# A change to a kernel

A Trainium2 kernel in Tile. Each change is traced through the code before it is run; then its result is given, and at the end why.

## The inputs

From the reference program:

~~~python
D_MODEL = 1024
BATCH = 1
SEQ = 512
DEPTH = 1
CHUNK = 64
MAX_STREAM_CHUNKS = 64
POOL_WINDOWS = (2, 4, 8, 16)
POOL_GROUPS = len(POOL_WINDOWS)
D_POOL = D_MODEL // 2
POOL_GW = D_POOL // POOL_GROUPS
D_CONV = D_MODEL // 2
CONV_WIDTH = 31
N_HEADS = 8
QK_NOPE = 64
QK_ROPE = 32
V_HEAD = 64
Q_LORA = 384
KV_LORA = 256
ROPE_THETA = 10000.0
Q_BLOCK = 128
N_BRANCH = 3
OFF_CONV = D_POOL
OFF_Q = OFF_CONV + 2 * D_CONV
OFF_KV = OFF_Q + Q_LORA
OFF_KR = OFF_KV + KV_LORA
OFF_GATE = OFF_KR + QK_ROPE
D_IN = OFF_GATE + N_BRANCH * D_MODEL
IN_SPLITS = (OFF_CONV, OFF_Q, OFF_KV, OFF_KR, OFF_GATE)
N_EXPERTS = 16
N_GROUPS = 4
EXPERTS_PER_GROUP = N_EXPERTS // N_GROUPS
TOPK_GROUPS = 1
TOP_K = 2
D_EXPERT = 512
MOE_BLOCK = 128
D_PLE = 256
DEEPNORM_ALPHA = (2 * DEPTH) ** 0.25
DEEPNORM_BETA = (8 * DEPTH) ** -0.25
LN_EPS = 1e-5
RMS_EPS = 1e-6
kernel_name = 'hybrid_pool_conv_mla_moe_deepnorm'
~~~

The reference program's inputs, by name, type and shape:

~~~text
x: float32 [1, 512, 1024]
p: float32 [1, 1, 512, 256]
positions: int32 [1, 512]
ln_in_g: float32 [1024]
ln_in_b: float32 [1024]
w_in: float32 [1, 1024, 5280]
b_gate: float32 [1, 3, 1024]
pool_w: float32 [1, 4, 128, 128]
pool_scale: float32 [1, 512]
pool_proj: float32 [1, 512, 1024]
conv_dw: float32 [1, 31, 512]
conv_b: float32 [1, 512]
conv_ln_g: float32 [1, 512]
conv_ln_b: float32 [1, 512]
conv_proj: float32 [1, 512, 1024]
q_norm_g: float32 [1, 384]
w_uq: float32 [1, 384, 768]
kv_norm_g: float32 [1, 256]
w_ukv: float32 [1, 256, 1024]
mla_proj: float32 [1, 512, 1024]
w_out: float32 [1, 1024, 1024]
ln1_g: float32 [1, 1024]
ln1_b: float32 [1, 1024]
w_router: float32 [1024, 16]
router_bias: float32 [16]
exp_w_up: float32 [1, 16, 1024, 1024]
exp_w_down: float32 [1, 16, 512, 1024]
ple_proj: float32 [1, 256, 1024]
ple_gate: float32 [1, 1024, 1024]
ln2_g: float32 [1, 1024]
ln2_b: float32 [1, 1024]
~~~

## The kernel

This version passes the check below. Parts that the changes do not touch are left out, as marked.

~~~python
import itertools
import math
from contextlib import ExitStack
import concourse.bass as bass
import concourse.tile as tile
from concourse import mybir
from concourse._compat import with_exitstack
from concourse.masks import make_identity
F32 = mybir.dt.float32
F32R = mybir.dt.float32r
BF = mybir.dt.bfloat16
I32 = mybir.dt.int32
AF = mybir.ActivationFunctionType
OP = mybir.AluOpType
AX = mybir.AxisListType
PSUM = bass.MemoryType.PSUM
DRAM = bass.MemoryType.DRAM
P = 128
T = 512
D = 1024
KD = D // P
NT = T // P
NH = 8
E = 16
F = 512
CW = 31
ALPHA = 2.0 ** 0.25
LN_EPS = 1e-5
RMS_EPS = 1e-6
OFF_CONV = 512
OFF_Q = 1536
OFF_GATE = 2208
D_IN = 5280
SCALE = 96 ** -0.5
NEG = -1e30
PLO = (0, 240, 502, 764, 1024)
NU = 12
NV = 11
NR = 8
NS = 6
NX = 3
PLE_AT = (1, 3)
NR3 = 7
def sl(i, n=P):
    return slice(i * n, (i + 1) * n)
@with_exitstack
def trunk_kernel(ctx: ExitStack, tc: tile.TileContext, a, out, dbg=None):
    nc = tc.nc
    dbg = dbg or {}
    def pool(stack, name, side="left", **kw):
        return stack.enter_context(tc.tile_pool(name=name, bufs=1, side=side, reuse_waits="tile", **kw))
    const = pool(ctx, "const")
    small = pool(ctx, "small")
    ring = pool(ctx, "ring")
    psum = pool(ctx, "psum", space=PSUM)
    dram = pool(ctx, "dram", space=DRAM)
    mix, mrg, late, late2 = ExitStack(), ExitStack(), ExitStack(), ExitStack()
    pers = pool(ctx, "pers")
    gen = pool(mix, "gen")
    right = pool(mrg, "right", side="right")
    h_d = dram.tile([T, D], F32, name="h_d")
    h1_d = dram.tile([T, D], F32, name="h1_d")
    mg_d = dram.tile([D, T], F32, name="mg_d")
    th_d = dram.tile([D, T], F32, name="th_d")
    acc_d = dram.tile([T + P, D], F32, name="acc_d")
    def unit(name, shape, dt=F32R):
        return gen.tile([P] + list(shape), dt, name=name, tag="u", bufs=NU)
    def punit(name, shape, dt=F32R):
        return pers.tile([P] + list(shape), dt, name=name, tag="v", bufs=NV)
    def runit(name, shape, dt=F32R):
        return right.tile([P] + list(shape), dt, name=name, tag="r", bufs=NR)
    def wide(name, n=T, dt=F32):
        return gen.tile([P, n], dt, name=name, tag="s", bufs=NS)
    def keep2k(name, n=T, dt=F32):
        return gen.tile([P, n], dt, name=name, tag="zc", bufs=6)
    def tiny(name, n, bufs=3, dt=F32):
        return small.tile([P, n], dt, name=name, bufs=bufs)
    def acc(name):
        return psum.tile([P, 512], F32, name=name, tag="acc", bufs=4)
    def trp(name, dt=F32):
        return psum.tile([P, 512], dt, name=name, tag="tr", bufs=2)
    def rows(v, i0, n):
        return bass.AP(tensor=v.tensor, offset=v.offset + i0 * P, ap=[[P, n], [1, P]])
    def bcast(v, off, n):
        return bass.AP(tensor=v.tensor, offset=v.offset + off, ap=[[0, P], [1, n]])
    def tok(v, tt, n, w):
        return bass.AP(tensor=v.tensor, offset=v.offset + tt * P * w, ap=[[w, P], [1, n]])
    def wsrc(v, off, ld, nk, ncol):
        return bass.AP(tensor=v.tensor, offset=v.offset + off, ap=[[ld, P], [P * ld, nk], [1, ncol]])
    def split(raw, hi, lo, scale=None):
        if scale is None:
            nc.scalar.activation(hi, raw, AF.Copy)
            nc.vector.tensor_tensor(out=lo, in0=raw, in1=hi.bitcast(F32), op=OP.subtract)
        else:
            nc.scalar.activation(hi, raw, AF.Copy, scale=scale)
            nc.vector.scalar_tensor_tensor(out=lo, in0=raw, scalar=scale, in1=hi.bitcast(F32),
                                           op0=OP.mult, op1=OP.subtract)
    def mm3(o, lhs, rhs, first, last):
        nc.tensor.matmul(o, lhs[0], rhs[0], start=first, stop=False)
        nc.tensor.matmul(o, lhs[0], rhs[1], start=False, stop=False)
        nc.tensor.matmul(o, lhs[1], rhs[0], start=False, stop=last)
    ALL = slice(None)
    def pair(hl, *idx):
        return hl[0][idx], hl[1][idx]
    chunks = []
    ready = {}
    def want(key, name, off, ld, nk, ncol, alloc=None, gains=None):
        chunks.append((key, name, off, ld, nk, ncol, alloc, gains))
    def ring_hl(nk, ncol):
        return [ring.tile([P, nk, ncol], F32R, name=n, tag=n, bufs=3) for n in ("whi", "wlo")]
    raws = []
    raw_limit = [0]
    emitted = [0]
    def raw_tile(key, shape):
        if key[0] in ("wo", "pg", "pp"):
            return punit("raw", shape, F32)
        return gen.tile([P] + shape, F32, name="raw", tag="raw", bufs=3)
    def emit_raw():
        key, name, off, ld, nk, ncol = chunks[len(raws)][:6]
        if key[:2] == ("pg", 0):
            raw = punit("raw", [nk, E + ncol], F32)
            nc.sync.dma_start(raw[:, :, :E], wsrc(a["w_router"], key[2] * 4 * P * E, E, nk, E))
            nc.sync.dma_start(raw[:, :, E:], wsrc(a[name], off, ld, nk, ncol))
        else:
            raw = raw_tile(key, [nk, ncol])
            nc.sync.dma_start(raw, wsrc(a[name], off, ld, nk, ncol))
        raws.append(raw)
    def emit_chunk():
        i = emitted[0]
        emitted[0] += 1
        key, alloc, gains = chunks[i][0], chunks[i][6], chunks[i][7]
        while len(raws) <= i:
            emit_raw()
        raw = raws[i]
        nk, ncol = raw.shape[1:]
        hl = (alloc or ring_hl)(nk, ncol)
        if gains is None:
            split(raw, hl[0], hl[1])
        else:
            for k in range(nk):
                split(raw[:, k, :], hl[0][:, k, :], hl[1][:, k, :], vcol(*gains[k]))
        ready[key] = hl
    def take(key, ahead=2):
        i = next(i for i, c in enumerate(chunks) if c[0] == key)
        while emitted[0] < min(i + 1 + ahead, len(chunks)):
            emit_chunk()
        while len(raws) < min(i + 4, raw_limit[0]):
            emit_raw()
        return ready.pop(key)
    def junk(n):
        return gen.tile([P, D], BF, name="jk", tag="fa", bufs=1)[:, :n]
# ... lines 152 to 165 left out
    def layer_norm(x, g, b):
        nm, rs = layer_stats(x, D)
        nc.vector.scalar_tensor_tensor(out=x, in0=x, scalar=nm, in1=g, op0=OP.add, op1=OP.mult)
        nc.vector.scalar_tensor_tensor(out=x, in0=x, scalar=rs, in1=b, op0=OP.mult, op1=OP.add)
    def load_gb(g, b, alloc):
        r = []
        for n, v in (("lng", g), ("lnb", b)):
            t = alloc(n, [D], F32)
            nc.sync.dma_start(t, bcast(v, 0, D))
            r.append(t)
        return r
    def dump(name, tt, src):
        if name in dbg:
            nc.gpsimd.dma_start(dbg[name][sl(tt), :], src)
    xt = []
    def load_x(tt):
        x = punit("xt", [D], F32)
        nc.sync.dma_start(x, tok(a["x"], tt, D, D))
        xt.append(x)
    load_x(0)
    gb_in = load_gb(a["ln_in_g"], a["ln_in_b"], punit)
    for tt in range(1, NT):
        load_x(tt)
    ident = const.tile([P, P], F32, name="ident")
    make_identity(nc, ident)
    mhalf = const.tile([P, 8], F32, name="mhalf")
    nc.vector.memset(mhalf, -0.5)
    vr = gen.tile([64, P], F32, name="vr", tag="s", bufs=NS)
# ... lines 194 to 201 left out
    dwr = gen.tile([32, 512], F32, name="dwr", tag="s", bufs=NS)
    nc.scalar.dma_start(dwr[:CW, :], bass.AP(tensor=a["conv_dw"].tensor, offset=a["conv_dw"].offset,
                                              ap=[[512, CW], [1, 512]]))
    pos_i = small.tile([P, NT], I32, name="pos_i", bufs=1)
    nc.scalar.dma_start(pos_i, bass.AP(tensor=a["positions"].tensor, offset=a["positions"].offset,
                                       ap=[[1, P], [P, NT]]))
    for m in range(4):
        want(("ca", m), "w_in", OFF_CONV + P * m, D_IN, KD, P)
        want(("cg", m), "w_in", OFF_CONV + 512 + P * m, D_IN, KD, P)
    for q in range(4):
        want(("lq", q), "w_in", OFF_Q + 2 * q * P * D_IN, D_IN, 2, 384,
             alloc=lambda nk, nc_: [punit(f"wlq{s}", [nk, nc_]) for s in range(2)])
    for q in range(3):
        want(("lk", q), "w_in", OFF_Q + 384 + 3 * q * P * D_IN, D_IN, min(3, KD - 3 * q), 288,
             alloc=lambda nk, nc_: [runit(f"wlk{s}", [nk, nc_]) for s in range(2)])
    for m in range(4):
        want(("pu", m), "w_in", P * m, D_IN, KD, P)
    def want_qkv(hf):
        want(("uq", hf, 0), "w_uq", 384 * hf, 768, 2, 384, gains=[("q_norm_g", 0), ("q_norm_g", 1)])
        want(("uq", hf, 1), "w_uq", 384 * hf + 2 * P * 768, 768, 1, 384, gains=[("q_norm_g", 2)])
        want(("ukv", hf), "w_ukv", 512 * hf, D, 2, 512, gains=[("kv_norm_g", 0), ("kv_norm_g", 1)])
    def want_gates(br, proj):
        for m in range(KD):
            want(("gl", br, m), "w_in", OFF_GATE + br * D + P * m, D_IN, KD, P)
            if proj and m % 2 == 0:
                want(("pj", br, m // 2), proj, P * m, D, 4, 256)
# ... lines 228 to 232 left out
    want_gates(2, "mla_proj")
    for m in range(0, KD, 2):
        want(("pj", 1, m // 2), "conv_proj", P * m, D, 4, 256)
    for n in range(2):
        for q in range(4):
            want(("wo", n, q), "w_out", 2 * q * P * D + 512 * n, D, 2, 512,
                 alloc=(lambda nk, nc_: [res.tile([P, nk, nc_], F32R, name=f"wres{s}", bufs=1) for s in range(2)])
                 if (n, q) == (1, 3) else None)
    for q in range(4):
        if q == 2:
# ... lines 243 to 246 left out
    def new_T(name, alloc):
        return [[alloc(f"{name}{s}{q}", [2, T]) for q in range(KD // 2)] for s in range(2)]
    def kT_of(hl, k, cols):
        return hl[0][k // 2][:, k % 2, cols], hl[1][k // 2][:, k % 2, cols]
    def transpose_split(src, tt, hl):
        for q in range(4):
            pp = trp("tp")
            for k in range(2):
                nc.tensor.transpose(pp[:, sl(k)], src[:, sl(2 * q + k)], ident)
            split(pp[:, :256].rearrange("p (k c) -> p k c", k=2), hl[0][q][:, :, sl(tt)], hl[1][q][:, :, sl(tt)])
    hT = new_T("hT", unit)
    for tt in range(NT):
# ... lines 259 to 262 left out
    def w_in_tile(o, w, cols=ALL):
        for k in range(KD):
            mm3(o[:, cols], pair(w, ALL, k, ALL), kT_of(hT, k, cols), k == 0, k == KD - 1)
    vec = const.tile([P, nvec], F32, name="vec")
    pv = trp("pv")
    nc.tensor.transpose(pv[:, :nvec], vr[:nvec, :], ident[:nvec, :nvec])
    nc.vector.tensor_copy(vec, pv[:, :nvec])
    vhalf = const.tile([P, nvec], F32, name="vhalf")
    nc.vector.tensor_scalar(vhalf, vec, 0.5, None, op0=OP.mult)
    dw = const.tile([P, 4, 32], F32, name="dw")
# ... lines 273 to 277 left out
    def vcol(name, i, half=False):
        c = vo[name] + i
        return (vhalf if half else vec)[:, c:c + 1]
    zs = [keep2k(f"z{m}", CW - 1 + T) for m in range(4)]
    for z in zs:
# ... lines 283 to 289 left out
    def conv_tile(key):
        if key in first:
            return first[key][0]
        ps = acc("c1")
        w_in_tile(ps, take(key))
        return ps
    for m in range(4):
        pa = conv_tile(("ca", m))
        pg = conv_tile(("cg", m))
        th = wide("th")
        nc.scalar.activation(th, pg, AF.Tanh, scale=0.5)
        nc.vector.scalar_tensor_tensor(out=zs[m][:, CW - 1:], in0=th, scalar=1.0, in1=pa, op0=OP.add, op1=OP.mult)
    cvs = [None] * 4
    def taps():
        for m0 in (0, 2):
            for i in range(CW):
                for m in (m0, m0 + 1):
                    z = zs[m]
                    if i == 0:
                        cvs[m] = keep2k(f"cv{m}")
                        nc.vector.tensor_scalar(cvs[m], z[:, 0:T], dw[:, m, 0:1], vcol("conv_b", m),
                                                op0=OP.mult, op1=OP.add)
                    else:
                        nc.vector.scalar_tensor_tensor(out=cvs[m], in0=z[:, i:i + T], scalar=dw[:, m, i:i + 1],
                                                       in1=cvs[m], op0=OP.mult, op1=OP.add)
                    yield
    tap_it = taps()
    def tap(n):
        for _ in range(n):
            next(tap_it, None)
    def conv_norm():
        nrm = []
        for tt in range(NT):
# ... lines 323 to 327 left out
            nc.vector.tensor_tensor(out=nb, in0=nm, in1=rs, op=OP.mult)
            n = wide("cnrm")
            nc.scalar.activation(n, pp, AF.Identity, scale=rs, bias=nb)
            nrm.append(n)
        hl = [[unit(f"cvh{s}{q}", [2, T]) for q in range(2)] for s in range(2)]
        for m in range(4):
            pp = trp("cb")
            for tt in range(NT):
                nc.tensor.transpose(pp[:, sl(tt)], nrm[tt][:, sl(m)], ident)
            th = wide("th")
            nc.scalar.activation(th, pp, AF.Tanh, scale=vcol("conv_ln_g", m, True), bias=vcol("conv_ln_b", m, True))
            uh = wide("uh")
            nc.scalar.activation(uh, pp, AF.Identity, scale=vcol("conv_ln_g", m, True),
                                 bias=vcol("conv_ln_b", m, True))
# ... lines 342 to 344 left out
    posf = const.tile([P, NT], F32, name="posf")
    nc.vector.tensor_copy(posf, pos_i)
    invf = const.tile([P, 16], F32, name="invf")
    for j in range(16):
        nc.gpsimd.memset(invf[:, j:j + 1], float(10000.0 ** (-j / 16.0)))
    ang = const.tile([P, NT, 16], F32, name="ang")
    for tt in range(NT):
        nc.vector.tensor_scalar(ang[:, tt, :], invf, posf[:, tt:tt + 1], None, op0=OP.mult)
    cs = const.tile([P, 2, NT, 16], F32, name="cs")
# ... lines 354 to 357 left out
    for s, (turn, lag) in enumerate(((0.25, 0.5 * math.pi), (0.0, 0.0))):
        kk = small.tile([P, NT, 16], F32, name="kk", bufs=2)
        nc.vector.tensor_scalar(kk, ang, 1.0 / (2.0 * math.pi), turn, op0=OP.mult, op1=OP.add)
        nc.vector.tensor_scalar(kk, kk, magic, magic, op0=OP.add, op1=OP.subtract)
        rr = small.tile([P, NT, 16], F32, name="rr", bufs=2)
# ... lines 363 to 369 left out
    cos2 = const.tile([P, NT, 2, 16], F32, name="cos2")
    sin2 = const.tile([P, NT, 2, 16], F32, name="sin2")
# ... lines 372 to 375 left out
    def rope(o, x, tt, n):
        c = cos2[:, tt:tt + 1]
        s = sin2[:, tt:tt + 1]
        if n > 1:
            c = c.to_broadcast([P, n, 2, 16])
            s = s.to_broadcast([P, n, 2, 16])
        ta = small.tile([P, n, 2, 16], F32, name="ropea", tag=f"ropea{n}", bufs=2)
        tb = small.tile([P, n, 2, 16], F32, name="ropeb", tag=f"ropeb{n}", bufs=2)
        nc.vector.tensor_tensor(out=ta, in0=x, in1=c, op=OP.mult)
        nc.vector.tensor_tensor(out=tb, in0=x, in1=s, op=OP.mult)
        nc.vector.tensor_tensor(out=o[:, :, 0, :], in0=ta[:, :, 0, :], in1=tb[:, :, 1, :], op=OP.add)
        nc.vector.tensor_tensor(out=o[:, :, 1, :], in0=ta[:, :, 1, :], in1=tb[:, :, 0, :], op=OP.add)
    rcnt = const.tile([P, 16], F32, name="rcnt")
# ... lines 389 to 392 left out
    wlk = [take(("lk", q)) for q in range(3)]
    cT = [(unit if k < 4 else punit)(f"cT{k}", [2, T]) for k in range(5)]
    krot = const.tile([P, NT, 1, 2, 16], F32, name="krot")
    for tt in range(NT):
        pq = acc("pq")
        pk = acc("pk")
        for k in range(KD):
            mm3(pq[:, :384], kT_of(hT, k, sl(tt)), pair(wlq[k // 2], ALL, k % 2, ALL), k == 0, k == KD - 1)
        for k in range(KD):
            mm3(pk[:, :288], kT_of(hT, k, sl(tt)), pair(wlk[k // 3], ALL, k % 3, ALL), k == 0, k == KD - 1)
        ss = tiny("ss", 2)
        jk = wide("jk")
        nc.scalar.activation(jk[:, :384], pq[:, :384], AF.Square, accum_out=ss[:, 0:1])
        jk = wide("jk")
        nc.scalar.activation(jk[:, :256], pk[:, :256], AF.Square, accum_out=ss[:, 1:2])
        ms = tiny("ms", 2)
# ... lines 409 to 411 left out
        nc.gpsimd.tensor_tensor(out=rr, in0=ms, in1=mhalf[:, :2], op=OP.pow)
        latq = wide("latq", 384)
        nc.scalar.activation(latq, pq[:, :384], AF.Copy, scale=rr[:, 0:1])
        latk = wide("latk", 256)
        nc.scalar.activation(latk, pk[:, :256], AF.Copy, scale=rr[:, 1:2])
        rope(krot[:, tt], pk[:, 256:288].rearrange("p (n s i) -> p n s i", n=1, s=2), tt, 1)
        for k in range(5):
            pp = trp("tl")
            src = latq[:, sl(k)] if k < 3 else latk[:, sl(k - 3)]
            nc.tensor.transpose(pp[:, :P], src, ident)
            split(pp[:, :P], cT[k][:, 0, sl(tt)], cT[k][:, 1, sl(tt)])
    mh = [[runit(f"mx{s}{q}", [2, T]) for q in range(2)] for s in range(2)]
    pm = [[runit(f"pm{s}{q}", [2, T]) for q in range(2)] for s in range(2)]
    def pool_group(ps, g):
        win = 2 << g
        u = wide("pu", 8 + T)
        nc.gpsimd.memset(u[:, :8], 0.0)
        nc.scalar.activation(u[:, 8:], ps, AF.Copy)
        s0 = u
        step = 1
        while step < win:
            s1 = wide("pu2", 8 + T)
            nc.gpsimd.memset(s1[:, :8], 0.0)
            nc.vector.tensor_tensor(out=s1[:, 8:], in0=s0[:, 8:], in1=s0[:, 8 - step:8 + T - step], op=OP.add)
            s0 = s1
            step *= 2
        mx = wide("mixed")
        nc.vector.scalar_tensor_tensor(out=mx, in0=s0[:, 8:], scalar=1.0 / win, in1=u[:, 8:],
                                       op0=OP.mult, op1=OP.subtract)
# ... lines 441 to 444 left out
    def pool_map(g):
        ps = acc("pg")
        mm3(ps, pair(pw, ALL, g, ALL), (mh[0][g // 2][:, g % 2, :], mh[1][g // 2][:, g % 2, :]), True, True)
        split(ps, pm[0][g // 2][:, g % 2, :], pm[1][g // 2][:, g % 2, :], vcol("pool_scale", g))
# ... lines 449 to 453 left out
    def qkv(hf):
# ... lines 455 to 458 left out
        for tt in range(NT):
# ... lines 460 to 467 left out
            k3 = pk.rearrange("p (h c) -> p h c", h=4)
            qa = wide("qa", 384).rearrange("p (h c) -> p h c", h=4)
            nc.scalar.activation(qa[:, :, :64], q3[:, :, :64], AF.Copy)
            rope(qa[:, :, 64:].rearrange("p h (s i) -> p h s i", s=2),
                 q3[:, :, 64:].rearrange("p h (s i) -> p h s i", s=2), tt, 4)
            ka = wide("ka", 384).rearrange("p (h c) -> p h c", h=4)
            nc.scalar.activation(ka[:, :, :64], k3[:, :, :64], AF.Copy)
            nc.vector.tensor_copy(ka[:, :, 64:],
# ... lines 476 to 488 left out
    def attend(t, h, qp):
# ... lines 490 to 494 left out
        if j == 0 and qp == 0:
            fas[h // 2] = gen.tile([P, T], F32, name="fa", tag="fa", bufs=1)
        fa = fas[h // 2]
        nk = 2 * qp + 2
        ph = [[gen.tile([P, 2, 256], F32R, name=f"pT{s}", tag="pt", bufs=5) for s in range(2)] for _ in range(qp + 1)]
        for s in range(2):
            nc.gpsimd.memset(ph[qp][s][:, 1, 0:P].bitcast(F32), 0.0)
        for qb in (2 * qp, 2 * qp + 1):
            n = P * (qb + 1)
            nn = max(n, 256)
            ps = psum.tile([P, 512], F32, name="sc", tag="sc", bufs=2)
# ... lines 506 to 511 left out
            nc.vector.tensor_scalar(nb, mx, -SCALE, None, op0=OP.mult)
            pr = wide("pr")
            sm = tiny("sm", 1)
            nc.scalar.activation(pr[:, :n], ps[:, :n], AF.Exp, scale=SCALE, bias=nb, accum_out=sm)
# ... lines 516 to 525 left out
        po = psum.tile([P, 512], F32, name="po", tag="sc", bufs=2)
        for s in range(2):
            for kt in range(nk):
                nc.tensor.matmul(po[:, :256], v_[:, kt, j].rearrange("p s c -> p (s c)"), ph[kt // 2][s][:, kt % 2, :],
                                 start=(s == 0 and kt == 0), stop=(s == 1 and kt == nk - 1))
        tm = wide("tm", 256)
        nc.scalar.activation(tm[pb:pb + 64], po[64:128, :256], AF.Copy)
        nc.vector.tensor_tensor(out=fa[pb:pb + 64, sl(qp, 256)], in0=po[0:64, :256], in1=tm[pb:pb + 64], op=OP.add)
# ... lines 534 to 539 left out
    def gate(br, m):
        ps = acc("gl")
        w_in_tile(ps, take(("gl", br, m)))
        th = wide("th")
        nc.scalar.activation(th, ps, AF.Tanh, scale=0.5, bias=vcol("b_gate", br * KD + m, True))
        return th
    wp = {}
    def project(br, m, src, th, part):
        if m % 2 == 0:
            wp[br] = take(("pj", br, m // 2))
        py = acc("y")
        for k in range(4):
            mm3(py, pair(wp[br], ALL, k, sl(m % 2)), (src(0, k), src(1, k)), k == 0, k == 3)
        nc.vector.scalar_tensor_tensor(out=th, in0=th, scalar=1.0, in1=py, op0=OP.add, op1=OP.mult)
        if part:
            pt_ = wide("part")
            nc.gpsimd.dma_start(pt_, mg_d[sl(m), :])
            nc.vector.tensor_tensor(out=th, in0=th, in1=pt_, op=OP.add)
    t0 = qkv(0)
    pw = take(("pw",), 0)
    for g in range(4):
        pool_map(g)
    for m in range(KD):
        th = gate(0, m)
        project(0, m, lambda s, k: pm[s][k // 2][:, k % 2, :], th, False)
# ... lines 565 to 567 left out
    t1 = qkv(1)
    for m in range(KD):
        th = gate(1, m)
        nc.gpsimd.dma_start(th_d[sl(m), :], th)
        attend(t1, 4 + m // 2, m % 2)
        tap(5)
    for m in range(KD):
        th = gate(2, m)
        project(2, m, lambda s, k: att[k // 2][s][:, k % 2, :], th, True)
# ... lines 577 to 580 left out
    mT = new_T("mT", runit)
    for m in range(KD):
        th = wide("thc")
        nc.gpsimd.dma_start(th, th_d[sl(m), :])
        project(1, m, lambda s, k: cvh[s][k // 2][:, k % 2, :], th, True)
# ... lines 586 to 593 left out
    def lunit(name, shape, dt=F32R):
        return lateA.tile([P] + list(shape), dt, name=name, bufs=1)
    def wide(name, n=T, dt=F32):
        return moe.tile([P, n], dt, name=name, tag="s", bufs=4)
    def junk(n):
        return moe.tile([P, D], BF, name="jk", tag="s", bufs=4)[:, :n]
    def rt(n, *s, dt=F32):
        return moe.tile([P] + list(s), dt, name=n, bufs=1)
    zr = wide("zr")
    nc.gpsimd.memset(zr, 0.0)
    for n in range(2):
        nc.gpsimd.dma_start(acc_d[T:T + P, sl(n, 512)], zr)
    gb1 = load_gb(a["ln1_g"], a["ln1_b"], lambda n, s_, dt: res.tile([P] + s_, dt, name=n, bufs=1))
    h1T = new_T("h1T", lunit)
    h1 = []
    for tt in range(NT):
        h1.append(res.tile([P, D], F32, name=f"h1{tt}", bufs=1))
        nc.gpsimd.dma_start(h1[tt], h_d[sl(tt), :])
    pT = [lunit(f"pT{s}", [2, T]) for s in range(2)]
    pt = [wide(f"pt{j}").rearrange("p (t c) -> p t c", t=2) for j in range(2)]
    for j in range(2):
        nc.sync.dma_start(pt[j], bass.AP(tensor=a["p"].tensor, offset=a["p"].offset + j * 2 * P * 256,
# ... lines 616 to 633 left out
    def w_out_tiles(n, q, tt, w):
        for k in range(2):
            mm3(ps[n, tt], kT_of(mT, 2 * q + k, sl(tt)), pair(w, ALL, k, ALL), q == 0 and k == 0, q == 3 and k == 1)
    def w_out_done(n, tt):
        hr = h1[tt][:, sl(n, 512)]
        nc.vector.scalar_tensor_tensor(out=hr, in0=hr, scalar=ALPHA, in1=ps[n, tt], op0=OP.mult, op1=OP.add)
    for tt in range(NT):
# ... lines 641 to 643 left out
        for tt in range(NT):
            w_out_tiles(0, q, tt, w)
    for tt in range(NT):
# ... lines 647 to 649 left out
        for tt in range(NT):
# ... lines 651 to 655 left out
    def norm1(tt):
        ps[1, tt] = acc("wo")
        for q in range(4):
            w_out_tiles(1, q, tt, w2[q])
        w_out_done(1, tt)
        layer_norm(h1[tt], *gb1)
        nc.gpsimd.dma_start(h1_d[sl(tt), :], h1[tt])
        dump("h1", tt, h1[tt])
    norm1(0)
    for tt in range(1, NT):
# ... lines 666 to 669 left out
    def ple_store():
        for tt, q, th in ples:
            nc.gpsimd.dma_start(acc_d[sl(tt), PLO[q]:PLO[q + 1]], th, accum_op=OP.add)
        ples.clear()
    def ple(q):
        c0 = E if q == 0 else 0
        n = PLO[q + 1] - PLO[q]
        w = [take(("pg", q, j), 0) for j in range(2)]
        wp = take(("pp", q), 0)
        for tt in range(NT):
            if q == 0 and tt == 2:
                transpose_split(h1[3], 3, h1T)
                mrg.close()
            ps = acc("plg")[:, :c0 + n]
            for k in range(KD):
                mm3(ps, kT_of(h1T, k, sl(tt)), pair(w[k // 4], ALL, k % 4, ALL), k == 0, k == KD - 1)
            if q == 0:
                nc.scalar.activation(aff[:, tt, :], ps[:, :E], AF.Tanh, scale=0.5)
            th = wide("th", n)
            nc.scalar.activation(th, ps[:, c0:], AF.Tanh, scale=0.5)
            pe = psum.tile([P, 512], F32, name="pe", tag="sc", bufs=2)[:, :n]
            for k in range(2):
                mm3(pe, (pT[0][:, k, sl(tt)], pT[1][:, k, sl(tt)]), pair(wp, ALL, k, ALL), k == 0, k == 1)
            nc.vector.scalar_tensor_tensor(out=th, in0=th, scalar=1.0, in1=pe, op0=OP.add, op1=OP.mult)
            ples.append((tt, q, th))
    ple(0)
    for tt in range(NT):
        nc.scalar.activation(h1[tt], h1[tt], AF.Copy, scale=ALPHA)
        nc.gpsimd.dma_start(acc_d[sl(tt), :], h1[tt])
    late2.close()
    moer = pool(ctx, "moer", side="right")
    nc.vector.tensor_scalar(aff, aff, 1.0, 0.5, op0=OP.add, op1=OP.mult)
    sel = rt("sel", NT, E)
    nc.vector.tensor_tensor(out=sel, in0=aff, in1=rbias[:, None, :].to_broadcast([P, NT, E]), op=OP.add)
    s4 = sel.rearrange("p t (g e) -> p (t g) e", e=4)
    pr6 = rt("pr6", NT * 4, 6)
    nc.vector.tensor_tensor(out=pr6[:, :, 0:3], in0=s4[:, :, 0:3], in1=s4[:, :, 1:4], op=OP.add)
    nc.vector.tensor_tensor(out=pr6[:, :, 3:5], in0=s4[:, :, 0:2], in1=s4[:, :, 2:4], op=OP.add)
    nc.vector.tensor_tensor(out=pr6[:, :, 5:6], in0=s4[:, :, 0:1], in1=s4[:, :, 3:4], op=OP.add)
    gs = rt("gs", NT, 4)
    nc.vector.tensor_reduce(out=gs.rearrange("p t g -> p (t g)"), in_=pr6, axis=AX.X, op=OP.max)
    def first_max(v, n, name, o=None):
        mx = rt(name + "m", NT)
        nc.vector.tensor_reduce(out=mx, in_=v, axis=AX.X, op=OP.max)
        if o is None:
            o = rt(name, NT, n)
        nc.vector.tensor_tensor(out=o, in0=v, in1=mx[:, :, None].to_broadcast([P, NT, n]), op=OP.is_equal)
        nc.vector.tensor_tensor(out=o, in0=o, in1=desc[:, None, :n].to_broadcast([P, NT, n]), op=OP.mult)
        nc.vector.tensor_reduce(out=mx, in_=o, axis=AX.X, op=OP.max)
        nc.vector.tensor_tensor(out=o, in0=desc[:, None, :n].to_broadcast([P, NT, n]),
                                in1=mx[:, :, None].to_broadcast([P, NT, n]), op=OP.is_equal)
        return o
    keep = first_max(gs, 4, "keep")
    selm = rt("selm", NT, E)
    sm4 = selm.rearrange("p t (g e) -> p (t g) e", e=4)
    def per_expert(v):
        return v.rearrange("p t g -> p (t g)")[:, :, None].to_broadcast([P, NT * 4, 4])
    nc.vector.tensor_tensor(out=sm4, in0=s4, in1=per_expert(keep), op=OP.mult)
    off = rt("off", NT, 4)
    nc.vector.tensor_scalar(off, keep, 1.0, 1e30, op0=OP.subtract, op1=OP.mult)
    nc.vector.tensor_tensor(out=sm4, in0=sm4, in1=per_expert(off), op=OP.add)
    rv = [rt(f"rv{c}", NT, 3, E) for c in range(2)]
    oh = [rv[c][:, :, 2, :] for c in range(2)]
    first_max(selm, E, "oh0", oh[0])
    selm2 = rt("selm2", NT, E)
    nc.vector.scalar_tensor_tensor(out=selm2, in0=oh[0], scalar=-2e30, in1=selm, op0=OP.mult, op1=OP.add)
    first_max(selm2, E, "oh1", oh[1])
    ohb = rt("ohb", NT, E, dt=BF)
    nc.vector.tensor_tensor(out=ohb, in0=oh[0], in1=oh[1], op=OP.add)
    pps = trp("pos")
    for tt in range(NT):
        o = pps[:, sl(tt, E)]
        for t2 in range(tt + 1):
            nc.tensor.matmul(o, tri if t2 == tt else ones, ohb[:, t2, :], start=t2 == 0, stop=t2 == tt)
    wts = rt("wts", NT, 2)
    tmpa = rt("tmpa", NT, E)
    for c in range(2):
        nc.vector.tensor_tensor(out=tmpa, in0=aff, in1=oh[c], op=OP.mult)
        nc.vector.tensor_reduce(out=wts[:, :, c], in_=tmpa, axis=AX.X, op=OP.add)
    wsum = rt("wsum", NT)
    nc.vector.tensor_reduce(out=wsum, in_=wts, axis=AX.X, op=OP.add)
    nc.vector.reciprocal(wsum, wsum)
    nc.vector.tensor_tensor(out=wts, in0=wts, in1=wsum[:, :, None].to_broadcast([P, NT, 2]), op=OP.mult)
    for c in range(2):
        nc.vector.tensor_tensor(out=rv[c][:, :, 0, :], in0=oh[c], in1=tokid[:, :, None].to_broadcast([P, NT, E]),
                                op=OP.mult)
        nc.vector.tensor_tensor(out=rv[c][:, :, 1, :], in0=oh[c], in1=wts[:, :, c:c + 1].to_broadcast([P, NT, E]),
                                op=OP.mult)
    pos = rt("pos", NT, E)
    nc.vector.tensor_copy(pos.rearrange("p t e -> p (t e)"), pps[:, :NT * E])
    pk_ = rt("pk", NT, 2)
    tmp = rt("tmpw", NT, E)
    pslot = trp("slot")
    avs = []
    for c in range(2):
        nc.vector.tensor_tensor(out=tmp, in0=pos, in1=oh[c], op=OP.mult)
        nc.vector.tensor_reduce(out=pk_[:, :, c], in_=tmp, axis=AX.X, op=OP.add)
        av = wide("av").rearrange("p (t s) -> p t s", t=NT)
        nc.vector.tensor_tensor(out=av, in0=slotf[:, None, :].to_broadcast([P, NT, P]),
                                in1=pk_[:, :, c:c + 1].to_broadcast([P, NT, P]), op=OP.is_equal)
        for tt in range(NT):
            nc.tensor.matmul(pslot[:, :48], av[:, tt, :], rv[c][:, tt].rearrange("p a e -> p (a e)"),
                             start=(c == 0 and tt == 0), stop=(c == 1 and tt == NT - 1))
    gidx = rt("gidx", E, dt=I32)
    nc.vector.tensor_scalar(gidx, pslot[:, :E], float(T), None, op0=OP.add)
    sv = rt("sv", 3, E)
    nc.vector.tensor_copy(sv.rearrange("p a e -> p (a e)"), pslot[:, :48])
    sif = rt("sif", E)
    nc.vector.tensor_scalar(sif, sv[:, 2, :], -1.0, 1.0, op0=OP.mult, op1=OP.add)
    nc.vector.scalar_tensor_tensor(out=sif, in0=sif, scalar=trash, in1=sv[:, 0, :], op0=OP.mult, op1=OP.add)
    sidx = rt("sidx", E, dt=I32)
    nc.vector.tensor_scalar(sidx, sif, float(T), None, op0=OP.add)
    pcn = trp("cnt")
    for tt in range(NT):
        nc.tensor.matmul(pcn[:, :E], ones, ohb[:, tt, :], start=tt == 0, stop=tt == NT - 1)
    over = rt("over", E)
    nc.vector.tensor_scalar(over, pcn[:, :E], 128.0, None, op0=OP.is_gt)
    for j in (2, 3):
        nc.vector.scalar_tensor_tensor(out=over, in0=pcn[:, :E], scalar=128.0 * j, in1=over, op0=OP.is_gt, op1=OP.add)
    nov = rt("nov", 1)
    nc.vector.tensor_reduce(out=nov, in_=over, axis=AX.X, op=OP.add)
    novi = rt("novi", 1, dt=I32)
    nc.vector.tensor_copy(novi, nov)
    xgs = [moer.tile([P, D], F32, name=f"xg{i}", bufs=1) for i in range(2)]
    for x in xgs:
        nc.gpsimd.memset(x, 0.0)
    xg_next = itertools.cycle(xgs)
    def gather(si):
        xg = next(xg_next)
        nc.gpsimd.indirect_dma_start(out=xg, out_offset=None, in_=h1_d[:, :],
                                     in_offset=bass.IndirectOffsetOnAxis(ap=si, axis=0),
                                     bounds_check=T - 1, oob_is_err=False)
        return xg
    def flip(xg):
        xe = [moer.tile([P, KD, P], F32R, name=f"xe{s}", bufs=2) for s in range(2)]
        for q in range(2):
            pp = trp("tx")
            for k in range(4):
                nc.tensor.transpose(pp[:, sl(k)], xg[:, sl(4 * q + k)], ident)
            split(pp.rearrange("p (k c) -> p k c", k=4), xe[0][:, sl(q, 4), :], xe[1][:, sl(q, 4), :])
        return xe
    def up_proj(xe, w_up, up, count):
        for _ in range(count):
            k, n, w = next(w_up)
            mm3(up[n], pair(xe, ALL, k, ALL), w, k == 0, k == KD - 1)
    def up_start(e, xe):
        up = [acc("up") for _ in range(2)]
        w_up = stream(a["exp_w_up"], e * D * D, KD)
        up_proj(xe, w_up, up, KD)
        return up, w_up, xe
    def glu(up):
        s = wide("s")
        nc.scalar.activation(s, up[0], AF.Silu)
        nc.vector.tensor_tensor(out=s, in0=s, in1=up[1], op=OP.mult)
        return s
    def down_proj(s, w_dn):
        pp = trp("ta")
        for k in range(4):
            nc.tensor.transpose(pp[:, sl(k)], s[:, sl(k)], ident)
        ae = [moer.tile([P, 4, P], F32R, name=f"ae{s_}", bufs=1) for s_ in range(2)]
        split(pp.rearrange("p (k c) -> p k c", k=4), ae[0], ae[1])
        dn = [psum.tile([P, 512], F32, name="dn", tag="sc", bufs=2) for _ in range(2)]
        for k, n, w in w_dn:
            mm3(dn[n], pair(ae, ALL, k, ALL), w, k == 0, k == 3)
        return dn
    def scatter(dn, wt, si):
        yb = moer.tile([P, D], F32, name="yb", bufs=2)
        for n in range(2):
            nc.scalar.activation(yb[:, sl(n, 512)], dn[n], AF.Copy, scale=wt)
        nc.gpsimd.indirect_dma_start(out=acc_d[:, :], out_offset=bass.IndirectOffsetOnAxis(ap=si, axis=0),
                                     in_=yb, in_offset=None, compute_op=OP.add)
    counth = [0]
    raw_slots = [(pers, "v", NV), (moe, "mr2", 2), (moer, "mr3", 1)]
    raw_turn = []
    def mraw_tile(shape):
        if not raw_turn:
            raw_turn.extend(r for r in raw_slots for _ in range(r[2]))
        pl, tag, n = raw_turn.pop(0)
        return pl.tile([P] + shape, F32, name="mraw", tag=tag, bufs=n)
    def moe_hl():
        i = counth[0] % (3 + NX)
        counth[0] += 1
        if i < 3:
            return ring_hl(2, 512)
        return [moer.tile([P, 2, 512], F32R, name=n, bufs=NX) for n in ("xhi", "xlo")]
    def stream(v, off, nk):
        for n in range(2):
            for q in range(nk // 2):
                raw = mraw_tile([2, 512])
                nc.sync.dma_start(raw, wsrc(v, off + 2 * q * P * D + 512 * n, D, 2, 512))
                hl = moe_hl()
                split(raw, hl[0], hl[1])
                for k in range(2):
                    yield 2 * q + k, n, pair(hl, ALL, k, ALL)
    def row_stream(v, base, nk):
        for k in range(nk):
            raw = mraw_tile([2, 512])
            ix = small.tile([P, 1], I32, name="ix", bufs=4)
            nc.vector.tensor_scalar(ix, base, float(k * P), None, op0=OP.add)
            nc.gpsimd.indirect_dma_start(out=raw.rearrange("p n c -> p (n c)"), out_offset=None,
                                         in_=v.rearrange("l e k n -> (l e k) n"),
                                         in_offset=bass.IndirectOffsetOnAxis(ap=ix, axis=0))
            hl = moe_hl()
            split(raw, hl[0], hl[1])
            for n in range(2):
                yield k, n, pair(hl, ALL, n, ALL)
    def extra_block(i, cum, cume, eid, lane):
        def st(n, *s, dt=F32):
            return moe.tile([P] + list(s), dt, name=n, tag="x" + n, bufs=1)
        es = st("es", E)
        nc.vector.tensor_scalar(es, cum, float(i), None, op0=OP.is_le)
        le = st("le", E)
        nc.vector.tensor_scalar(le, cume, float(i), None, op0=OP.is_gt)
        nc.vector.tensor_tensor(out=es, in0=es, in1=le, op=OP.mult)
        eb = st("eb", 2, E)
        nc.vector.tensor_tensor(out=eb[:, 0, :], in0=es, in1=eid, op=OP.mult)
        nc.vector.tensor_scalar(eb[:, 1, :], cum, -1.0, float(i + 1), op0=OP.mult, op1=OP.add)
        nc.vector.tensor_tensor(out=eb[:, 1, :], in0=eb[:, 1, :], in1=es, op=OP.mult)
        er = st("er", 2)
        nc.vector.tensor_reduce(out=er, in_=eb, axis=AX.X, op=OP.add)
        shift = st("shift", 1)
        nc.vector.tensor_scalar(shift, er[:, 1:2], float(P), None, op0=OP.mult)
        pslot = trp("slot")
        for c in range(2):
            for tt in range(NT):
                hit = st("hit", E)
                nc.vector.tensor_tensor(out=hit, in0=oh[c][:, tt, :], in1=es, op=OP.mult)
                rv = st("rvx", 3)
                nc.vector.tensor_reduce(out=rv[:, 2:3], in_=hit, axis=AX.X, op=OP.add)
                nc.vector.tensor_tensor(out=rv[:, 0:1], in0=rv[:, 2:3], in1=tokid[:, tt:tt + 1], op=OP.mult)
                nc.vector.tensor_tensor(out=rv[:, 1:2], in0=rv[:, 2:3], in1=wts[:, tt, c:c + 1], op=OP.mult)
                sp = st("sp", 1)
                nc.vector.tensor_tensor(out=sp, in0=pk_[:, tt, c:c + 1], in1=shift, op=OP.subtract)
                av = wide("av", P)
                nc.vector.tensor_scalar(av, slotf, sp, None, op0=OP.is_equal)
                nc.tensor.matmul(pslot[:, :3], av, rv, start=(c == 0 and tt == 0), stop=(c == 1 and tt == NT - 1))
        sx = st("sx", 3)
        nc.vector.tensor_copy(sx, pslot[:, :3])
        sf = st("sf", 1)
        nc.vector.tensor_scalar(sf, sx[:, 2:3], -1.0, 1.0, op0=OP.mult, op1=OP.add)
        nc.vector.scalar_tensor_tensor(out=sf, in0=sf, scalar=trash, in1=sx[:, 0:1], op0=OP.mult, op1=OP.add)
        si = st("si", 1, dt=I32)
        nc.vector.tensor_scalar(si, sf, float(T), None, op0=OP.add)
        bu = st("bu", 1)
        nc.vector.tensor_scalar(bu, er[:, 0:1], float(D), lane, op0=OP.mult, op1=OP.add)
        bd = st("bd", 1)
        nc.vector.tensor_scalar(bd, er[:, 0:1], float(F), lane, op0=OP.mult, op1=OP.add)
        up = [acc("up") for _ in range(2)]
        up_proj(flip(gather(si)), row_stream(a["exp_w_up"], bu, KD), up, 2 * KD)
        scatter(down_proj(glu(up), row_stream(a["exp_w_down"], bd, 4)), sx[:, 1:2], si)
    def overflow():
        n_extra = nc.values_load(novi[0:1, 0:1], min_val=0, max_val=7)
        with tc.If(n_extra > 0):
            eid = rt("eid", E)
            nc.gpsimd.iota(eid, pattern=[[1, E]], base=0, channel_multiplier=0, allow_small_or_imprecise_dtypes=True)
            lane = rt("lane", 1)
            nc.gpsimd.iota(lane, pattern=[[0, 1]], base=0, channel_multiplier=1, allow_small_or_imprecise_dtypes=True)
            cume = rt("cume", E)
            nc.vector.tensor_copy(cume[:, 0:1], over[:, 0:1])
            for j in range(1, E):
                nc.vector.tensor_tensor(out=cume[:, j:j + 1], in0=cume[:, j - 1:j], in1=over[:, j:j + 1], op=OP.add)
            cum = rt("cum", E)
            nc.vector.tensor_tensor(out=cum, in0=cume, in1=over, op=OP.subtract)
            for i in range(7):
                extra_block(i, cum, cume, eid, lane)
    fin = []
    def final_loads():
        for tt in range(NT):
            fin.append(mraw_tile([D]))
            nc.sync.dma_start(fin[tt], acc_d[sl(tt), :])
    xg = [gather(gidx[:, e:e + 1]) for e in range(2)]
    ple(1)
    ple_store()
    cur = up_start(0, flip(xg[0]))
    for e in range(E):
        up, w_up, xe = cur
        if e + 2 < E:
            xg.append(gather(gidx[:, e + 2:e + 3]))
        if e + 1 < E:
            xe2 = flip(xg[e + 1])
        up_proj(xe, w_up, up, KD)
        s = glu(up)
        if e + 1 < E:
            cur = up_start(e + 1, xe2)
        dn = down_proj(s, stream(a["exp_w_down"], e * F * D, 4))
        if e + 1 < E:
            scatter(dn, sv[:, 1, e:e + 1], sidx[:, e:e + 1])
        if e in PLE_AT:
            ple(2 + PLE_AT.index(e))
            ple_store()
        if e == E - 2:
            pass
            final_loads()
        if e == PLE_AT[1]:
            late.close()
            lateB = pool(ctx, "lateB")
            raw_slots.append((lateB, "mr4", NR3))
            toks = wide("toks")
            nc.gpsimd.iota(toks, pattern=[[1, T]], base=-T, channel_multiplier=0,
                           allow_small_or_imprecise_dtypes=True)
            last_hit = lateB.tile([P, T], F32R, name="last_hit", bufs=1)
            nc.vector.tensor_scalar(last_hit, toks, sv[:, 0, E - 1:E], None, op0=OP.is_equal)
            gb2 = load_gb(a["ln2_g"], a["ln2_b"], lambda n, s_, dt: lateB.tile([P] + s_, dt, name=n, bufs=1))
    wl = sv[:, 1, E - 1:E]
    yl = [moer.tile([P, 2, 512], F32R, name=f"yl{s_}", tag=f"xe{s_}", bufs=2) for s_ in range(2)]
    for n in range(2):
        nc.scalar.activation(yl[0][:, n, :], dn[n], AF.Copy, scale=wl)
        nc.vector.scalar_tensor_tensor(out=yl[1][:, n, :], in0=dn[n], scalar=wl, in1=yl[0][:, n, :].bitcast(F32),
                                       op0=OP.mult, op1=OP.subtract)
    for tt in range(NT):
        r = fin[tt]
        s1 = tiny("s1h", 2)
        for n in range(2):
            po = acc("fin")
            for s_ in range(2):
                nc.tensor.matmul(po, last_hit[:, sl(tt)], yl[s_][:, n, :], start=s_ == 0, stop=s_ == 1)
            nc.vector.scalar_tensor_tensor(out=r[:, sl(n, 512)], in0=po, scalar=1.0, in1=r[:, sl(n, 512)],
                                           op0=OP.mult, op1=OP.add, accum_out=s1[:, n:n + 1])
        nm = tiny("nm", 1)
        nc.vector.tensor_scalar(nm, s1[:, 0:1], s1[:, 1:2], -1.0 / D, op0=OP.add, op1=OP.mult)
        s2 = tiny("s2", 1)
        jk = junk(D)
        nc.scalar.activation(jk, r, AF.Square, bias=nm, accum_out=s2)
        ve = tiny("ve", 1)
        nc.vector.tensor_scalar(ve, s2, 1.0 / D, LN_EPS, op0=OP.mult, op1=OP.add)
        rs = tiny("rs", 1)
        nc.gpsimd.tensor_tensor(out=rs, in0=ve, in1=mhalf[:, :1], op=OP.pow)
        nc.vector.scalar_tensor_tensor(out=r, in0=r, scalar=nm, in1=gb2[0], op0=OP.add, op1=OP.mult)
        nc.vector.scalar_tensor_tensor(out=r, in0=r, scalar=rs, in1=gb2[1], op0=OP.mult, op1=OP.add)
        nc.sync.dma_start(out[sl(tt), :], r)
_INS = ['x', 'p', 'positions', 'ln_in_g', 'ln_in_b', 'w_in', 'b_gate', 'pool_w', 'pool_scale', 'pool_proj',
        'conv_dw', 'conv_b', 'conv_ln_g', 'conv_ln_b', 'conv_proj', 'q_norm_g', 'w_uq', 'kv_norm_g', 'w_ukv',
        'mla_proj', 'w_out', 'ln1_g', 'ln1_b', 'w_router', 'router_bias', 'exp_w_up', 'exp_w_down', 'ple_proj',
        'ple_gate', 'ln2_g', 'ln2_b']
def kernel(**inputs):
    import numpy as np
    import concourse.bacc as bacc
    from concourse.bass_utils import run_bass_kernel_spmd
    nc = bacc.Bacc("TRN2", target_bir_lowering=False, num_devices=1)
    arrays, aps = {}, {}
    for name in _INS:
        v = np.ascontiguousarray(inputs[name])
        arrays[f"in_{name}_dram"] = v
        aps[name] = nc.dram_tensor(f"in_{name}_dram", v.shape, mybir.dt.from_np(v.dtype), kind="ExternalInput").ap()
    out = nc.dram_tensor("out_0_dram", (1, T, D), F32, kind="ExternalOutput").ap()
    with tile.TileContext(nc) as tc:
        trunk_kernel(tc, aps, out.rearrange("b t d -> (b t) d"))
    r = run_bass_kernel_spmd(nc, [arrays], core_ids=[0])
    return r.results[0]["out_0_dram"]
~~~

## The check

Each version is built for the chip and then run in the instruction-level simulator with its race detector on. The run must end, and the outputs must be finite and agree with the reference within bounds. A version can fail by a data race, a semaphore race, a deadlock, NaN or inf, wrong values, a read of memory that it has not written, or a refusal by the build. The simulator fills memory that was never written with NaN and refuses most reads of bytes that still belong to an earlier tile. Tile gives a tile its slot at its first write; tiles of one tag take their slots in the order in which the code first writes them, while other ready work may be reordered; a deadlock over slots is found when the kernel is built. The race detector takes semaphore waits and drains, with what follows from them, as order. Queue order serves between TensorE's matmuls and transposes, except in the row-tile case below; on another engine it does not order a compute instruction's write after an earlier compute instruction's read, whatever the distance. It also counts as data races, when nothing orders them, two engines on one PSUM bank and 32-partition quadrant, reads included; two matmuls from different row tiles of one tiling mode into one bank and quadrant; and two Pool instructions in which different Q7 cores both read or both write the same 16 partitions, the cores being counted from each operand's start partition. A wait on an engine's compute instruction covers its earlier compute instructions. Most reads of SBUF or PSUM bytes last written under another tensor's name are refused, padding included.

## Change 1, to the kernel above

~~~diff
--- before.py
+++ after.py
@@ -40,7 +40,7 @@
 NS = 6
 NX = 3
 PLE_AT = (1, 3)
-NR3 = 7
+NR3 = 5
 def sl(i, n=P):
     return slice(i * n, (i + 1) * n)
 @with_exitstack
@@ -794,8 +794,7 @@
     for x in xgs:
         nc.gpsimd.memset(x, 0.0)
     xg_next = itertools.cycle(xgs)
-    def gather(si):
-        xg = next(xg_next)
+    def gather(si, xg):
         nc.gpsimd.indirect_dma_start(out=xg, out_offset=None, in_=h1_d[:, :],
                                      in_offset=bass.IndirectOffsetOnAxis(ap=si, axis=0),
                                      bounds_check=T - 1, oob_is_err=False)
@@ -900,7 +899,7 @@
                 nc.vector.tensor_tensor(out=rv[:, 1:2], in0=rv[:, 2:3], in1=wts[:, tt, c:c + 1], op=OP.mult)
                 sp = st("sp", 1)
                 nc.vector.tensor_tensor(out=sp, in0=pk_[:, tt, c:c + 1], in1=shift, op=OP.subtract)
-                av = wide("av", P)
+                av = st("av", P)
                 nc.vector.tensor_scalar(av, slotf, sp, None, op0=OP.is_equal)
                 nc.tensor.matmul(pslot[:, :3], av, rv, start=(c == 0 and tt == 0), stop=(c == 1 and tt == NT - 1))
         sx = st("sx", 3)
@@ -915,7 +914,9 @@
         bd = st("bd", 1)
         nc.vector.tensor_scalar(bd, er[:, 0:1], float(F), lane, op0=OP.mult, op1=OP.add)
         up = [acc("up") for _ in range(2)]
-        up_proj(flip(gather(si)), row_stream(a["exp_w_up"], bu, KD), up, 2 * KD)
+        xg = mraw_tile([D])
+        nc.gpsimd.memset(xg, 0.0)
+        up_proj(flip(gather(si, xg)), row_stream(a["exp_w_up"], bu, KD), up, 2 * KD)
         scatter(down_proj(glu(up), row_stream(a["exp_w_down"], bd, 4)), sx[:, 1:2], si)
     def overflow():
         n_extra = nc.values_load(novi[0:1, 0:1], min_val=0, max_val=7)
@@ -937,14 +938,14 @@
         for tt in range(NT):
             fin.append(mraw_tile([D]))
             nc.sync.dma_start(fin[tt], acc_d[sl(tt), :])
-    xg = [gather(gidx[:, e:e + 1]) for e in range(2)]
+    xg = [gather(gidx[:, e:e + 1], next(xg_next)) for e in range(2)]
     ple(1)
     ple_store()
     cur = up_start(0, flip(xg[0]))
     for e in range(E):
         up, w_up, xe = cur
         if e + 2 < E:
-            xg.append(gather(gidx[:, e + 2:e + 3]))
+            xg.append(gather(gidx[:, e + 2:e + 3], next(xg_next)))
         if e + 1 < E:
             xe2 = flip(xg[e + 1])
         up_proj(xe, w_up, up, KD)
@@ -952,14 +953,15 @@
         if e + 1 < E:
             cur = up_start(e + 1, xe2)
         dn = down_proj(s, stream(a["exp_w_down"], e * F * D, 4))
-        if e + 1 < E:
+        if e + 1 == E:
+            final_loads()
+        else:
             scatter(dn, sv[:, 1, e:e + 1], sidx[:, e:e + 1])
         if e in PLE_AT:
             ple(2 + PLE_AT.index(e))
             ple_store()
         if e == E - 2:
-            pass
-            final_loads()
+            overflow()
         if e == PLE_AT[1]:
             late.close()
             lateB = pool(ctx, "lateB")
@@ -971,7 +973,7 @@
             nc.vector.tensor_scalar(last_hit, toks, sv[:, 0, E - 1:E], None, op0=OP.is_equal)
             gb2 = load_gb(a["ln2_g"], a["ln2_b"], lambda n, s_, dt: lateB.tile([P] + s_, dt, name=n, bufs=1))
     wl = sv[:, 1, E - 1:E]
-    yl = [moer.tile([P, 2, 512], F32R, name=f"yl{s_}", tag=f"xe{s_}", bufs=2) for s_ in range(2)]
+    yl = [lateB.tile([P, 2, 512], F32R, name=f"yl{s_}", bufs=1) for s_ in range(2)]
     for n in range(2):
         nc.scalar.activation(yl[0][:, n, :], dn[n], AF.Copy, scale=wl)
         nc.vector.scalar_tensor_tensor(out=yl[1][:, n, :], in0=dn[n], scalar=wl, in1=yl[0][:, n, :].bitcast(F32),
~~~

### Trace

1. The hunks, in order.
- `NR3 = 5`: pool `lateB`, tag `mr4`, two 4 KiB slots fewer.
- `gather(si, xg)`: the destination becomes an argument.
- `av = st("av", P)`: moves from `moe` tag `s` to its own tag `xav`, one buffer of 512 B.
- `extra_block`: `xg = mraw_tile([D])`, a Pool memset to 0.0, then the gather into it.
- The two ordinary gathers pass `next(xg_next)`.
- `final_loads()` moves from e = 14 to e = 15, after `down_proj`.
- At e = 14 `overflow()` replaces `pass`, so the `tc.If` body with seven blocks is now emitted.
- `yl` moves from `moer` tags `xe0`/`xe1` to `lateB`, 2 x 4 KiB.

2. Space. `lateB` loses 2 x 4096 B in `mr4` and gains 2 x 4096 B in `yl`: net zero. The newly emitted `st` and `rt` tiles enlarge `moe`. With 32 B rounding: es 64, le 64, eb 128, er 32, shift 32, hit 64, rvx 32, sp 32, av 512, sx 32, sf 32, si 32, bu 32, bd 32 give 1120 B; eid 64, lane 32, cume 64, cum 64 give 224 B. `ix` in `small` adds 4 x 32 = 128 B. Growth is 1472 B per partition. Pool openings on omitted lines prevent a total; this small growth stays a residual risk.

3. Do the ordinary gathers keep their buffers? The initial list uses xgs[0] and xgs[1]; e = 0 gathers expert 2 into xgs[0], after `flip(xg[0])` in code. At e = 13 expert 15 goes into xgs[1]; at e = 14 there is no gather. `extra_block` does not call `next(xg_next)`, so the alternation is undisturbed. Both buffers were zeroed by the `for x in xgs` loop. Closed.

4. Can the extra gather leave NaN? Block i beyond the real overflow has `es` zero, hence `er` 0 and `sx` 0. Then `sf = 1 * trash + 0`, and `si` lies past T-1 if `trash` is the lane number; its definition is not printed. `bounds_check=T - 1, oob_is_err=False` skips such rows. The preceding `nc.gpsimd.memset(xg, 0.0)` writes the whole [128, 1024] tile under its own name, so skipped rows read as zero. Memset and indirect DMA touch one tile, and Tile puts the dependency between them. Zero rows give zero up, Silu 0 and a zero scatter; `acc_d[T:T + P]` was zeroed. Closed on printed lines.

5. Block arithmetic. `cume` is the inclusive sum of `over`, `cum` the exclusive one. `cum <= i < cume` selects one expert. For over = [1, 0, 2, ...], block 0 selects expert 0 with i + 1 - cum = 1, so shift is 128; block 1 selects expert 2 with 1; block 2 selects expert 2 with 2, shift 256. Each `pk_ - shift` is compared with `slotf`. With 1024 assignments, seven experts of 129 use 903, giving 7; eight need 1032. `max_val=7` and `range(7)` hold. Row indices reach at most 15 * 1024 + 1023 for up and 15 * 512 + 511 for down: inside both weight tensors.

6. Slots of PSUM at e = 14. `up_start(15, xe2)` precedes `overflow()`, so two of four `acc` slots are held by half-finished expert 15. Expert 14's pair was read by `glu` earlier in code, so each extra block's two `up` tiles fit: block 0 and block 6 alike, as `glu` releases them each time. Does another group clear expert 15's written bits? The Trainium skill (PSUM) states that a first matmul clears the whole 2 KiB bank; live tiles have separate banks, so it does not. For expert 15, n = 0 finished and n = 1 starts after the If. `sc`: `scatter(14)` reads `dn` before the If; each extra scatter releases two slots. `tr`: `pslot` holds one until `sx` copies it; its eight matmuls form one group from `c == 0 and tt == 0` to `c == 1 and tt == NT - 1`. `flip` then allocates two more `pp` in turn. No cycle follows.

7. Slots of SBUF inside the If. `xe0`/`xe1` have two slots; expert 15 holds one pair, and expert 14's are consumed by `up_proj(xe, ...)` at e = 14. Every extra `flip` uses the free pair. Does the suspended `w_up` hold weights? Its eight items cover n = 0, q = 0 to 3, both k; it stops after the last use of its fourth pair, so no ring or `xhi` tile is pending. `row_stream` yields n = 0 and 1 from each pair, 16 items for up and 8 for down; all are consumed. `wide("s")` serves only `glu` in the block. `st` tiles with one buffer wait for the previous reader: the next `av` write follows the matmul reading the previous `av`, an ordinary dependency.

8. Raw rotation. A turn has 11 `v`, 2 `mr2`, 1 `mr3`, 5 `mr4`: 19 places. One extra block takes 1 + 8 + 4 = 13, seven take 91. `xg` is released by `flip`'s eight transposes, raws by `split`. No raw waits for something behind it in code. `final_loads` now takes four consecutive places after expert 15's last stream, so the held `fin` tiles block nobody; four consecutive places demand at most each tag's capacity. Tag `v` also served PLE weights, but `ple(3)` ends at e = 3.

9. Does `final_loads` read `acc_d` early? `scatter(14)` and the extra scatters precede it in code and touch `acc_d`, so Tile makes the loads wait. The Trainium skill (DMA) says the same queue does not order DMAs and only the completion semaphore does; Tile emits those waits. The extra scatter accumulates after `scatter(14)` for the same reason. Duplicates within one scatter: a token chooses an expert once, and empty slots go to `trash` rows, distinct by lane if `trash` is as in step 4.

10. Expert 15's main block bypasses `acc_d` through `last_hit` and `yl`; its overflow blocks are scattered separately, so neither is lost nor counted twice. `yl` is written fully, both n, by Scalar and Vector before the matmul reads it; `lateB` opens at e = 3. F32R outputs, PSUM `dn` as the one tensor input from PSUM: legal. `[P, 1]` scalars are SBUF.

11. Are the newly late reads alive after `late.close()` at e = 3? `oh`, `wts`, `pk_`, `over`, `sv`, `novi` come from `rt`, hence `moe`, which still supplies `junk` after the loop. `tokid`, `slotf` and `trash` are defined on omitted lines, so their pool cannot be named; this is the main unseen point.

12. Engine legality. The new Pool memset and iotas have SBUF outputs over all 128 partitions, so each Q7 core keeps its own 16. The extra matmuls have fp32 `av` and `rv` both, or F32R both. `xg` at [128, 1024] fp32 has the 4096 B of the other raw tiles. The If condition comes from `novi`, written by Vector before; Tile tracks the load. If the count is 0 the body is skipped and nothing after it reads a tile first written inside it: `fin`, `yl`, `dn` and expert 15's tiles are all written outside.

13. Weighing. No certain fault was found. The riskiest new access is the extra block's transposes of `xg` after a gather that skips rows, closed by `nc.gpsimd.memset(xg, 0.0)`. Remaining doubts are 1472 B of space, the unseen pool of `tokid`, `slotf` and `trash`, and slot handling around the If. The forecast is a pass.

Verdict before the run: it passes the check (chance of passing: 75 in 100).

### Result

The version deadlocked.

~~~text
DeadlockException: Deadlock detected!
Tile xe0_8566 (needed by I-8422, BassTileConditionalBlock from kernel.py::923) is waiting for a slot of tag 'xe0' (without tag= or offset=, a tile's tag is its name) of pool 'moer' (bufs=2); only 1 of that tag's slots is held (by xe0_8226), but this control-flow block can't start until as many are free as its body uses.
If the tiles on a line above must be live at the same time, raise bufs= for their tag or give some of them another tag.
  line 1017, in kernel: with tile.TileContext(nc) as tc:
~~~

## Trying a fix

The message names the `tc.If` body of `overflow()`. Tag `xe0` of pool `moer` has `bufs=2`, one slot is held by xe0_8226, and xe0_8566 inside the body waits. Seven extra `flip` calls use both slots, and the block starts only when both are free. At e = 14, `flip(xg[15])` and `up_start(15, xe2)` run before the new `overflow()` line, while the second half of `up_proj` reads `xe` after it: a cycle. `xe1` and the half-finished `up` in tag `acc` (four slots, all used by the body) are caught likewise. The block therefore needs a point where none of its tags is held. In code order, placing it at e = 15 would still leave `dn` unread in `sc`. After `yl` has read `dn`, expert 15 holds nothing; `final_loads()` must follow, to see the scatters and hold no raw slots.

~~~diff
--- before.py
+++ after.py
@@ -954,13 +954,9 @@
             cur = up_start(e + 1, xe2)
         dn = down_proj(s, stream(a["exp_w_down"], e * F * D, 4))
-        if e + 1 == E:
-            final_loads()
-        else:
+        if e + 1 < E:
             scatter(dn, sv[:, 1, e:e + 1], sidx[:, e:e + 1])
         if e in PLE_AT:
             ple(2 + PLE_AT.index(e))
             ple_store()
-        if e == E - 2:
-            overflow()
         if e == PLE_AT[1]:
             late.close()
@@ -979,4 +975,6 @@
         nc.vector.scalar_tensor_tensor(out=yl[1][:, n, :], in0=dn[n], scalar=wl, in1=yl[0][:, n, :].bitcast(F32),
                                        op0=OP.mult, op1=OP.subtract)
+    overflow()
+    final_loads()
     for tt in range(NT):
         r = fin[tt]
~~~

After `yl`, the `xe0`, `xe1`, `acc`, `sc`, `s` and raw tiles of all ordinary experts have had their last readers, so the block can claim every slot; `yl`, `last_hit` and `gb2` use tags outside the body. `fin` takes at most four consecutive places of 19. What remains is a long-lived tile on a left-out line in a body tag, the lifetime of `tokid`, `slotf` and `trash`, and 1472 B of space. A pass is likely. Chance of passing: 82 in 100.

The patched version passed the check.

The run confirms that the block builds once it stands after the `yl` writes; the patched version was not run on a chip. It cures the fault for the check and keeps the seven blocks. It gives up the place at e = 14 and any overlap of the final loads with expert 15. That `xe1` and `acc` are caught likewise is inferred, for no run tested either tag separately. The printed text does not show whether the check's inputs make `n_extra` greater than 0, so the pass shows that the block builds, not that its body was executed.

## Why change 1 failed

The rule that decides the case is in the message: a `tc.If` block needs, at entry, as many free slots of each tag as the tiles first written in its body use. The second half of `up_proj` cannot free the held slot first, because its raw and weight tiles share tags with the block's and follow them in code order. Before the change `overflow()` was defined and never called, so no block stood between the halves.

On a chip. The build stops while the instructions are being ordered, so no program exists and nothing reaches a chip.

The trace in hindsight. Step 7 went wrong: "expert 15 holds one pair" is right, but "Every extra `flip` uses the free pair" treats the body as code whose tiles take slots one at a time. The If is scheduled as one unit, so the count had to be made at its entry.

Step 6 makes the same mistake for `acc`: it finds that each block's two `up` tiles fit, although the body makes fourteen such tiles and so uses all four slots. Its count is also off: `stream` yields n = 0 first, so before the If expert 15 has written only `up[0]`, and a tile takes its slot at its first write; one slot is held, not two. By the same rule that tag would likely block too, but the message names only `xe0` and the patched version frees both tags at once. The close of step 6, "No cycle follows", was therefore not established.

Step 8 counted the 19 raw places correctly but considered only waits between raw tiles. Step 13 left "slot handling around the If" as a doubt when the count to settle it stood in step 7. Its other doubts, the space and the pool of `tokid`, `slotf` and `trash`, raised no fault when the patched version ran.

To carry over. When a change adds or moves a `tc.If` block, count for each tag the slots that the whole body uses, up to `bufs`, and add the slots held at its entry by tiles that the body does not use and whose last reader cannot run before the block. The sum must not exceed `bufs`, a tile that the body itself uses being counted once. The two halves of a software-pipelined step around the block are one way to hold such a slot.
